# A change to a kernel

A Trainium2 kernel in raw Bass. Each change is traced through the code before it is run; then its result is given, and at the end why.

## The inputs

From the reference program:

~~~python
D_MODEL = 1024
BATCH = 1
SEQ = 1024
DEPTH = 2
DEC_BATCH = 8
DEC_SEQ = 4
PAST_LEN = 256
PAGE_SIZE = 128
N_A_LAYERS = DEPTH // 2
N_B_LAYERS = DEPTH - N_A_LAYERS
N_HEADS = 16
HEAD_DIM = D_MODEL // N_HEADS
CONV_WIDTH = 31
D_FF = 256 * math.ceil(8 * D_MODEL / (3 * 256))
Q_BLOCK = 128
LOGIT_BIAS_INIT = -6.0
RMS_EPS = 1e-6
LN_EPS = 1e-5
kernel_name = 'yoco_conformer_conv_stick_breaking_step'
_drawn_inputs = setup_inputs
def setup_inputs(seed: int = 0) -> dict:
    key = jax.random.key(seed)
    ks = jax.random.split(key, 32)
    f32 = jnp.float32
    n_pages = PAST_LEN // PAGE_SIZE
    n_used = DEC_BATCH * n_pages
    n_phys = n_used + max(1, n_used // 4)
    hd = N_HEADS * HEAD_DIM
    def nrm(k, shape, scale=1.0):
        return jax.random.normal(k, shape, f32) * scale
    page_table = jax.random.permutation(ks[5], n_phys)[:n_used].reshape(DEC_BATCH, n_pages).astype(jnp.int32)
    return {
        'x_prompt': nrm(ks[0], (BATCH, SEQ, D_MODEL)),
        'x_sample': nrm(ks[1], (DEC_BATCH, DEC_SEQ, D_MODEL)),
        'state_conv': nrm(ks[2], (N_A_LAYERS, DEC_BATCH, CONV_WIDTH - 1, D_MODEL), 0.5),
        'cache_k': nrm(ks[3], (n_phys, PAGE_SIZE, N_HEADS, HEAD_DIM)),
        'cache_v': nrm(ks[4], (n_phys, PAGE_SIZE, N_HEADS, HEAD_DIM)),
        'page_table': page_table,
        'norm_mix': 1.0 + nrm(ks[6], (DEPTH, D_MODEL), 0.02),
        'norm_ffn': 1.0 + nrm(ks[7], (DEPTH, D_MODEL), 0.02),
        'conv_w_pw1': nrm(ks[8], (N_A_LAYERS, D_MODEL, 2 * D_MODEL), D_MODEL ** -0.5),
        'conv_b_pw1': nrm(ks[9], (N_A_LAYERS, 2 * D_MODEL), 0.02),
        'conv_w_dw': nrm(ks[10], (N_A_LAYERS, CONV_WIDTH, D_MODEL), CONV_WIDTH ** -0.5),
        'conv_b_dw': nrm(ks[11], (N_A_LAYERS, D_MODEL), 0.02),
        'conv_ln_g': 1.0 + nrm(ks[12], (N_A_LAYERS, D_MODEL), 0.02),
        'conv_ln_b': nrm(ks[13], (N_A_LAYERS, D_MODEL), 0.02),
        'conv_w_pw2': nrm(ks[14], (N_A_LAYERS, D_MODEL, D_MODEL), D_MODEL ** -0.5),
        'conv_b_pw2': nrm(ks[15], (N_A_LAYERS, D_MODEL), 0.02),
        'kv_norm': 1.0 + nrm(ks[16], (D_MODEL,), 0.02),
        'w_kv': nrm(ks[17], (D_MODEL, 2 * hd), D_MODEL ** -0.5),
        'w_q': nrm(ks[18], (N_B_LAYERS, D_MODEL, hd), 0.5 * D_MODEL ** -0.5),
        'w_o': nrm(ks[19], (N_B_LAYERS, hd, D_MODEL), hd ** -0.5),
        'b_logit': LOGIT_BIAS_INIT + nrm(ks[24], (N_B_LAYERS, N_HEADS), 0.5),
        'ffn_w_gate': nrm(ks[20], (DEPTH, D_MODEL, D_FF), D_MODEL ** -0.5),
        'ffn_w_up': nrm(ks[21], (DEPTH, D_MODEL, D_FF), D_MODEL ** -0.5),
        'ffn_w_down': nrm(ks[22], (DEPTH, D_FF, D_MODEL), D_FF ** -0.5),
        'final_norm': 1.0 + nrm(ks[23], (D_MODEL,), 0.02),
    }
def setup_inputs(seed=0):
    import zlib
    import numpy as np
    out = dict(_drawn_inputs(seed))
    spreads = {}
    factors = {'cache_k': 3.433,
     'norm_ffn': 3.001,
     'conv_ln_g': 3.802,
     'conv_ln_b': 4.125,
     'kv_norm': 8.21,
     'w_q': 2.948,
     'final_norm': 8.446,
     'conv_b_pw2': 4.222}
    for name, (base, spread) in spreads.items():
        noise = np.random.default_rng([zlib.crc32(name.encode()), seed]).standard_normal(out[name].shape)
        drawn = base * np.exp(spread * noise) if base else spread * noise
        out[name] = __import__('jax').numpy.asarray(drawn.astype(out[name].dtype))
    for name, factor in factors.items():
        out[name] = (out[name] * factor).astype(out[name].dtype)
    return out
~~~

## The kernel

This version passes the check below. Parts that the changes do not touch are left out, as marked.

~~~python
from contextlib import ExitStack
import numpy as np
import concourse.bass as bass
from concourse import mybir
F32 = mybir.dt.float32
F32R = mybir.dt.float32r
I32 = mybir.dt.int32
ALU = mybir.AluOpType
ACT = mybir.ActivationFunctionType
ds = bass.ds
P = 128
D = 1024
KC = D // P
SEQ = 1024
NB, NQ = 8, 4
NS = NB * NQ
T = SEQ + NS
NTG = 3
TG = T // NTG
PT2 = SEQ - 2 * TG
FC = 2816 // P
NG = FC // 2
H, DH = 16, 64
W = 31
PAD = W - 1
PE_TAPS = 7
LATE_PE_TAPS = (8, 16)
LOOP_CHUNKS = KC - 2
# ... lines 29 to 35 left out
RMS_EPS, LN_EPS = 1e-6, 1e-5
# ... lines 37 to 47 stand in the diff
NPAR = sum(n for _, n in PARAMS)
# ... lines 49 to 56 left out
UNITS = U_FFN1 + 3 * FC
# ... lines 58 to 98 stand in the diff
PAIR_FIRST, FOUR_FIRST = layer_jobs(2), layer_jobs(4)
# ... lines 100 to 103 left out
def tiles_until(jobs, u, tg=NTG - 1):
    return jobs.index((u, tg)) + 1
# ... lines 106 to 111 stand in the diff
    ctx = ExitStack()
    def sem(name):
        return ctx.enter_context(nc.semaphore(name))
    def sb(name, shape, dt=F32, stack=None):
        return (stack or ctx).enter_context(nc.sbuf_tensor(name, shape, dt))
    PASSED[0] = sem("waits_passed")
    x = sb("x", [P, KC, T])
    xh = sb("xh", [P, KC, T], F32R)
    xl = sb("xl", [P, KC, T], F32R)
# ... lines 121 to 125 left out
    mean_w = sb("mean_w", [P, P])
# ... lines 127 to 133 stand in the diff
    lnv = sb("lnv", [P, TG])
    xg = sb("xg", [P, 3, TG])
    q_dec = sb("q_dec", [P, KC, NB, 2 * NQ])
    with ExitStack() as r:
        cv = sb("cv", [P, KC, T], F32, r)
        us = sb("us", [P, KC, NB, SLOT], F32, r)
        ub = sb("ub", [P, PAD + SEQ], F32, r)
    with ExitStack() as r:
# ... lines 142 to 166 stand in the diff
        kn = sb("kn", [P, KC, NS], F32, r)
        vnew = sb("vnew", [NS, D], F32, r)
        b_dec = sb("b_dec", [1, QT], F32, r)
        one_row = sb("one_row", [1, P], F32, r)
# ... lines 171 to 189 stand in the diff
        off[name] = o
# ... lines 191 to 195 left out
    def tgs(tg):
        return slice(tg * TG, (tg + 1) * TG)
# ... lines 198 to 204 left out
    consts = sem("consts")
    const_steps = sem("const_steps")
    class Norm:
        def __init__(self, name):
            self.sq = sem(name + "_sq")
            self.ssq = sem(name + "_ssq")
            self.ms = sem(name + "_ms")
            self.ln = sem(name + "_ln")
            self.rstd = sem(name + "_rstd")
            self.xg = sem(name + "_xg")
            self.hi = sem(name + "_hi")
            self.ready = sem(name + "_ready")
    n_mix0, n_ffn0, n_kv, n_ffn1, n_fin = (Norm(n) for n in ("mix0", "ffn0", "kv", "ffn1", "fin"))
    class Requant:
        def __init__(self, name):
            self.rstd = None
            self.xg, self.hi, self.ready = sem(name + "_xg"), sem(name + "_hi"), sem(name + "_ready")
# ... lines 222 to 224 left out
        sig = sem("glu_sig")
        out = sem("glu_out")
        diag = sem("conv_diag")
# ... lines 228 to 235 left out
        sq = sem("ln_sq")
        sqr = sem("ln_sqr")
        ln = sem("ln_ln")
        rstd = sem("ln_rstd")
        y = sem("ln_y")
        act = sem("ln_act")
        hi = sem("ln_hi")
# ... lines 243 to 246 left out
        def __init__(self, index):
            self.base = index * NTG * KC
# ... lines 249 to 258 left out
    class Ffn:
        up = sem("ffn_up")
        silu = sem("ffn_silu")
        mul = sem("ffn_mul")
        hi = sem("ffn_hi")
        lo = sem("ffn_lo")
        down = sem("ffn_down")
        add = sem("ffn_add")
        def __init__(self, index):
            self.hidden = index * FC * NTG
            self.outs = index * NG * KC * NTG
    f0, f1 = Ffn(0), Ffn(1)
    class Att:
# ... lines 272 to 290 stand in the diff
    class Dec:
        k_in = [sem(f"kp_in{i}") for i in range(4)]
        v_in = [sem(f"vp_in{i}") for i in range(4)]
# ... lines 294 to 298 left out
        clip = sem("dec_clip")
        exp = sem("dec_exp")
        ln = sem("dec_ln")
        s = sem("dec_s")
        s_mask = sem("dec_s_mask")
        cum = sem("dec_cum")
# ... lines 305 to 307 left out
        o_hi = sem("dec_o_hi")
        o_lo = sem("dec_o_lo")
# ... lines 310 to 312 left out
    def _(sp):
# ... lines 314 to 321 left out
        for n in range(2):
# ... lines 323 to 357 stand in the diff
        sp.dma_start(b_dec[:], bias_dec).then_inc(Dec.new_in, 16)
        sp.wait_ge(Dec.page_in, 16)
# ... lines 360 to 371 left out
    def _(pool):
# ... lines 373 to 380 left out
        pool.affine_select(out=ident[:], in_=ident[:], compare_op=ALU.not_equal, fill=1.0, base=0,
                           pattern=[[-1, P]], channel_multiplier=1).then_inc(consts, 1)
        pool.affine_select(out=neg_tri[:], in_=neg_tri[:], compare_op=ALU.is_ge, fill=0.0, base=0,
                           pattern=[[-1, P]], channel_multiplier=1).then_inc(consts, 1)
# ... lines 385 to 400 left out
        def decode_conv(part, chunks):
# ... lines 402 to 408 left out
            for k in range(W):
# ... lines 410 to 415 left out
                pool.tensor_tensor(acc, tap, bias if k == 0 else acc, ALU.add).then_inc(Glu.dec, 1)
        decode_conv(0, slice(0, DEC_SPLIT))
        decode_conv(1, slice(DEC_SPLIT, KC))
        pool.wait_ge(Glu.dec, 4 * W)
# ... lines 420 to 453 stand in the diff
            for n, (base, pat, mul) in enumerate((
# ... lines 455 to 467 left out
    def _(act):
# ... lines 469 to 471 left out
        for tg in range(NTG):
            act.dma_start(x[:, :, tgs(tg)], x_t[:, tgs(tg)].rearrange("(c p) t -> p c t", p=P)).then_inc(x_in[tg], 16)
        act.dma_start(par[:], params).then_inc(par_in, 16)
        act.dma_start(us[:], conv_state).then_inc(us_in, 16)
# ... lines 476 to 482 stand in the diff
        def inv_rms(n, tg, bank):
            if tg:
                act.wait_ge(n.rstd, tg)
# ... lines 486 to 489 left out
        def split_norm(n, tg):
            for c in range(KC):
                j = tg * KC + c
                act.wait_ge(n.xg, j + 1)
                act.activation(xh[:, c, tgs(tg)], xg[:, j % 3], ACT.Copy).then_inc(n.hi, 1)
        def norm(n, bank_of):
            table(LN_EXP_SET)
            for tg in range(NTG):
# ... lines 498 to 504 stand in the diff
                square(n_mix0, tg * KC + c, x[:, c, tgs(tg)])
# ... lines 506 to 508 left out
        def conv_chunk(it, u):
            c = it * 2 + u
            taps = pe_taps(c)
            wait_alone(act, Glu.taps, c + 1)
            for k in range(taps):
                mm = act.activation(diag(k), ident[:], ACT.Copy, scale=pcol("w_dw", c * W + (W - taps + k)))
            mm.then_inc(Glu.diag, 1)
            for tg in range(NTG):
                j = it * (2 * NTG) + (u * NTG + tg)
                act.wait_ge(Glu.done, j + 1)
                wait_alone(act, Glu.out, j + 3)
                act.activation(sq[:, tg % 2], B[tg][:, 0:TG], ACT.Sigmoid, bias=pcol("b_pw1", c + KC))\
                   .then_inc(Glu.sig, 1)
            wait_alone(act, Glu.out, it * (2 * NTG) + (u * NTG + 3 + NTG))
            act.dma_start(u_tail[ds(c, 1)].rearrange("a p n -> (a p) n"), ubs[u][:, SEQ:SEQ + PAD])\
               .then_inc(Glu.saved[u], 16)
            wait_alone(act, Glu.taps, c + 2)
            for h in range(2):
                ins = act.activation(cv[:, ds(c, 1), h * QT:(h + 1) * QT].rearrange("p a t -> p (a t)"), DN[h][:],
                                     ACT.Identity, bias=pcol("b_dw", c))
            ins.then_inc(Glu.init, 1)
# ... lines 530 to 570 left out
        def ffn(f, n_next):
            def tile(it, jj, cc, parity, tg):
                j = it * 6 + (f.hidden + jj)
                act.wait_ge(f.up, j + 1)
# ... lines 575 to 581 stand in the diff
            group(0, 0, FIRST_GROUP_JOBS)
# ... lines 583 to 633 left out
        for j, (c, tg) in enumerate(PAIR_LAST):
# ... lines 635 to 642 left out
        for tg in range(NTG):
            split_norm(n_mix1, tg)
        store_values(KC - 2)
# ... lines 646 to 681 stand in the diff
            act.wait_ge(Dec.exp, n + 1)
            act.activation(ds_sb[0:rows, i], ds_sb[0:rows, i], ACT.Ln, bias=1.0).then_inc(Dec.ln, 1)
        for n, (i, rows) in enumerate(((2, NS), (1, P), (0, P))):
# ... lines 685 to 696 left out
        for tg in range(NTG):
            inv_rms(n_fin, tg, B[tg])
        for tg in range(NTG):
            for c in range(KC):
                act.wait_ge(n_fin.xg, tg * KC + c + 1)
                act.dma_start(y_t[c * P:(c + 1) * P, tgs(tg)], x[:, c, tgs(tg)]).then_inc(y_out, 16)
        act.wait_ge(y_out, 16 * NTG * KC)
    @block.vector
# ... lines 705 to 719 stand in the diff
            v.wait_ge(n.sq, base + (jj + 1))
            v.wait_ge(n.ssq, base + (jj + 2))
            v.tensor_tensor(ssq[:, tgs(tg)], ssq[:, tgs(tg)], sq[:, jj % 2], ALU.add).then_inc(n.ssq, 1)
# ... lines 723 to 737 left out
        for tg in range(NTG):
# ... lines 739 to 741 left out
        for tg in range(NTG):
# ... lines 743 to 825 left out
        for tg in range(NTG):
            normalise(n_ffn0, "g_ffn0", tg)
        def ffn(f, n_next):
# ... lines 829 to 840 stand in the diff
                    for tg in range(NTG):
# ... lines 842 to 862 left out
        for tg in range(NTG):
# ... lines 864 to 872 left out
        for c, tg in PAIR_FIRST:
# ... lines 874 to 884 left out
        for tg in range(NTG):
# ... lines 886 to 889 left out
        for c, tg in PAIR_FIRST:
            stage_lo(l_q, c, tg)
            if tg == NTG - 1:
                for e in range(2):
# ... lines 894 to 940 stand in the diff
        for n, (i, rows) in enumerate(((2, NS), (1, P), (0, P))):
            v.wait_ge(Dec.ln, n + 1)
            v.tensor_tensor(ds_sb[0:rows, i], Z[i][0:rows, :], ds_sb[0:rows, i], ALU.max).then_inc(Dec.s, 1)
        v.wait_ge(Dec.o_hi, 2)
        for e in range(2):
            rows = slice(DH * e, DH * e + DH)
            v.tensor_tensor(xl[rows, :, SEQ:T].rearrange("p c (b q) -> p c b q", q=NQ),
# ... lines 948 to 953 stand in the diff
        ffn(f1, n_fin)
        for tg in range(NTG):
            v.wait_ge(n_fin.rstd, tg + 1)
            for c in range(KC):
                v.scalar_tensor_tensor(out=x[:, c, tgs(tg)], in0=x[:, c, tgs(tg)], scalar=pcol("g_final", c),
                                       in1=rstd[:, tgs(tg)], op0=ALU.mult, op1=ALU.mult).then_inc(n_fin.xg, 1)
    @block.tensor
    def _(pe):
# ... lines 962 to 970 stand in the diff
        def unit_ready(u):
            pe.wait_ge(w_split, u + (1 + RAW))
        def project(slot, tg, bank, done, release, ready=None):
            out = bank[:, 0:TG]
            first = True
# ... lines 976 to 990 left out
        def linear(l, first_unit, jobs, ready, after=None):
# ... lines 992 to 1001 left out
        for tg in range(NTG):
            mean_square(n_mix0, tg, A[tg], (tg + 1) * KC)
        def conv_chunk(it, u):
            unit_ready(it * 4 + 2 * u)
            unit_ready(it * 4 + (2 * u + 1))
            for tg in range(NTG):
                pe.wait_ge(Glu.out, it * (2 * NTG) + (u * NTG + tg + 1))
                ready = (n_mix0.ready, tg * KC) if u == 0 else None
                project(2 * u, tg, A[tg], None, tg == 0, ready)
                project(2 * u + 1, tg, B[tg], Glu.done, tg == NTG - 1)
            taps = pe_taps(it * 2 + u)
            pe.wait_ge(Glu.diag, it * 2 + (u + 1))
            pe.wait_ge(Glu.out, it * (2 * NTG) + (u * NTG + NTG + 3))
            for h in range(2):
                for k in range(taps):
# ... lines 1017 to 1027 stand in the diff
            if c == 0 or c == DEC_SPLIT:
                pe.wait_ge(Glu.dec, 2 * W if c == 0 else 4 * W)
            for tg in range(NTG):
                mm = pe.matmul(A[tg][:, 0:TG], mean_w[:], cv[:, c, tgs(tg)], start=(c == 0), stop=(c == KC - 1))
                if c == KC - 1:
                    mm.then_inc(Glu.mean, 1)
        for tg in range(NTG):
# ... lines 1035 to 1049 left out
        def ffn(f, first_unit, n_in, n_next):
            def gate_up(it, unit, parity, ready):
                jobs = GROUP_JOBS if ready is None else FIRST_GROUP_JOBS
                for jj, (cc, tg) in enumerate(jobs):
# ... lines 1054 to 1060 stand in the diff
                    project(s + 1, tg, B[jj % 3], f.up, tg == NTG - 1)
            def down_tile(s, parity, c, tg, n, it, release):
                pe.wait_ge(f.add, it * 24 + (f.outs + n + 1))
                first = True
                for kk in range(2):
                    w = slice(((c % 4) * 2 + kk) * P, ((c % 4) * 2 + kk + 1) * P)
                    for i, (a, b) in enumerate(((wh, hh), (wh, hl), (wl, hh))):
                        mm = pe.matmul(DN[n % 2][:, 0:TG], a[:, s + c // 4, w], b[:, 2 * parity + kk, tgs(tg)],
                                       start=first, stop=(kk == 1 and i == 2))
                        if first and release:
                            mm.then_inc(w_done, 1)
# ... lines 1072 to 1078 stand in the diff
                    for tg in range(NTG):
                        down_tile(s, parity, c, tg, c * NTG + tg, it, c % 4 == 0 and tg == 0)
# ... lines 1081 to 1087 stand in the diff
                down(it * 2, base + 4, s0, 0)
                gate_up(it * 2 + 2, base + 6, 0, None)
                down(it * 2 + 1, base + 10, (s0 + 2) % RING, 1)
# ... lines 1091 to 1097 stand in the diff
                    down_tile(s0, 0, c, tg, tg * KC + c, NG - 1, release)
# ... lines 1099 to 1103 left out
        def turn(c):
            pe.wait_ge(l_v.out, l_v.base + 6 + tiles_until(PAIR_LAST, c))
            for i in range(3):
                n = 3 * c + i
                pe.wait_ge(v_copy, n + 1)
                for b in range(4 * i, min(4 * i + 4, 9)):
                    rows = min(P, T - b * P)
                    mm = pe.transpose(DN[n % 2][0:rows, (b % 4) * P:(b % 4 + 1) * P],
                                      stage[:, c % 2, b * P:b * P + rows], ident[:])
# ... lines 1113 to 1161 stand in the diff
            pe.matmul(Z[i][0:rows, :], one_row[0:1, 0:rows], b_dec[:], start=True, stop=True)
# ... lines 1163 to 1213 left out
def kernel(x_prompt, x_sample, state_conv, cache_k, cache_v, page_table, norm_mix, norm_ffn, conv_w_pw1, conv_b_pw1,
# ... lines 1215 to 1237 left out
    ins = {
# ... lines 1239 to 1241 left out
        "conv_state": state,
# ... lines 1243 to 1249 stand in the diff
    nc = bacc.Bacc("TRN2", target_bir_lowering=False, num_devices=1)
    ins = {name: np.ascontiguousarray(v) for name, v in ins.items()}
# ... lines 1252 to 1265 left out
~~~

## The check

Each version is built for the chip and then run in the instruction-level simulator with its race detector on. The run must end, and the outputs must be finite and agree with the reference within bounds. A version can fail by a data race, a semaphore race, a deadlock, NaN or inf, wrong values, a read of memory that it has not written, or a refusal by the build. The simulator fills memory that was never written with NaN and refuses most reads of bytes that still belong to an earlier tile.

## Change 1, to the kernel above

~~~diff
--- before.py
+++ after.py
@@ -37,11 +37,11 @@
 RAW, RING = 2, 4
 QT = 512
 CLIP = 30.0
-EXP_CLIP = 2.0 ** 60
+MASKED = -1e30
 DEC_SPLIT = 6
-NZ = 6
+NZ = 4
 LEAD = 5
-MASKED = -1e30
+AT_TILES = 3
 LN_EXP_SET = 6
 PARAMS = [("g_mix0", 8), ("g_ffn0", 8), ("g_kv", 8), ("g_mix1", 8), ("g_ffn1", 8), ("g_final", 8),
           ("b_pw1", 16), ("b_dw", 8), ("ln_g", 8), ("ln_b", 8), ("b_pw2", 8), ("w_dw", 8 * W)]
@@ -58,41 +58,31 @@
 UNITS_CONV = U_PW2
 UNITS_ATT = U_O + 2
 assert UNITS % 4 == 0 and UNITS_CONV % 4 == 0 and UNITS_ATT % 4 == 0
-def attention_steps():
-    steps = []
-    for e in range(2):
-        for qt in range(SEQ // QT):
-            top = (qt + 1) * (QT // P) - 1
-            for b in range(top, -1, -1):
-                c0 = max(0, P * (b - qt * (QT // P)))
-                steps.append(dict(e=e, qt=qt, b=b, c0=c0, diag=b >= qt * (QT // P), first=b == top, last=b == 0,
-                                  carry0=min(QT, c0 + P) if b >= qt * (QT // P) else 0))
-    sums = 0
-    for s in steps:
-        sums += not s["first"]
-        s["sums"] = sums
-    return steps
-STEPS = attention_steps()
-NSTEP = len(STEPS)
-NSUM = STEPS[-1]["sums"]
-HSTEP = NSTEP // 2
-QSTEP = QT // P
-def sums_until(t):
-    return STEPS[t]["sums"] + 2 - (0 if t >= 0 else NSUM)
-def attention_slots(eng, stages):
-    for slot in range(-LEAD, 0):
-        for f, lead in stages:
-            if slot + lead >= 0:
-                f(0, slot + lead)
-    with eng.Fori(0, H // 2 - 1) as it:
-        for slot in range(NSTEP):
-            for f, lead in stages:
-                t = slot + lead
-                f(it if t < NSTEP else it + 1, t % NSTEP)
-    for slot in range(NSTEP):
-        for f, lead in stages:
-            if slot + lead < NSTEP:
-                f(H // 2 - 1, slot + lead)
+HEAD_CHUNKS = (
+    ((3, 0, 4),), ((0, 0, 1), (2, 0, 3)), ((5, 2, 4),), ((1, 0, 2), (5, 0, 2)), ((4, 1, 4),), ((6, 3, 4),),
+    ((4, 0, 1), (6, 0, 3)), ((7, 4, 4),), ((7, 0, 4),))
+NCHUNK = len(HEAD_CHUNKS)
+NATT = H * NCHUNK
+PAIR = 2 * NCHUNK
+REST_TILE = {3: 0, 5: 1, 1: 2, 4: 0, 6: 1, 7: 2}
+SMALL_REST = {0: 0, 2: P + 1}
+REST_FREE = {0: -2, 1: -7, 2: -2, 3: 0, 4: 1, 5: 4, 7: 4}
+OUT_CHUNK = {NCHUNK + 3: 0, PAIR - 1: 1}
+class Segment:
+    def __init__(self, qb, low, n, off):
+        self.qb, self.low, self.n = qb, low, n
+        self.off = off
+        self.cols = slice(off, off + n * P)
+        self.first, self.last = low + n == qb + 1, low == 0
+def chunk(g):
+    off, out = 0, []
+    for qb, low, n in HEAD_CHUNKS[g % NCHUNK]:
+        out.append(Segment(qb, low, n, off))
+        off += n * P
+    assert off == QT
+    return out
+def place(g):
+    return g // PAIR, g // NCHUNK % 2, g // NCHUNK
 def layer_jobs(wide):
     return [(u, tg) for tg in range(NTG) for u in range(wide)] + \
            [(u, tg) for u in range(wide, KC) for tg in range(NTG)]
@@ -106,6 +96,9 @@
 def wait_alone(eng, semaphore, value):
     eng.wait_ge(semaphore, value)
     eng.sem_inc(PASSED[0], 1)
+def wait_count(eng, semaphore, count):
+    if count > 0:
+        eng.wait_ge(semaphore, count)
 PASSED = [None]
 def build(nc, x_t, params, wstream, conv_state, cache_kt, cache_v, page_table, bias_row, bias_dec,
           y_t, u_tail, us_tail, k_t, v_nat, k_scr, q_scr):
@@ -127,7 +120,7 @@
     ident = sb("ident", [P, P])
     neg_tri = sb("neg_tri", [P, P])
     neg_one = sb("neg_one", [P, P])
-    neg_tri_r = sb("neg_tri_r", [P, P], F32R)
+    ident_r = sb("ident_r", [P, P], F32R)
     rstd = sb("rstd", [P, T])
     ssq = sb("ssq", [P, T])
     sq = sb("sq", [P, 2, TG])
@@ -142,25 +135,23 @@
         hh = sb("hh", [P, 4, T], F32R, r)
         hl = sb("hl", [P, 4, T], F32R, r)
         sg = sb("sg", [P, 2, TG], F32, r)
-        hf = sb("hf", [P, 2, TG], F32, r)
     with ExitStack() as r:
         stage = sb("stage", [P, 2, T], F32, r)
         stage_h = sb("stage_h", [P, 2, SEQ], F32R, r)
         stage_l = sb("stage_l", [P, 2, SEQ], F32R, r)
         vn = sb("vn", [P, 6, QT], F32, r)
     with ExitStack() as r:
-        sh_sb = sb("sh_sb", [P, 3, QT], F32R, r)
-        sl_sb = sb("sl_sb", [P, 3, QT], F32R, r)
-        a_sb = sb("a_sb", [P, 3, QT], F32, r)
-        neg_stri_r = sb("neg_stri_r", [P, P], F32R, r)
-        ident_r = sb("ident_r", [P, P], F32R, r)
+        s_sb = sb("s_sb", [P, NZ, QT], F32, r)
+        at_sb = sb("at_sb", [P, AT_TILES, QT], F32, r)
+        q1_sb = [sb("q1h_sb", [P, SEQ], F32R, r), sb("q1l_sb", [P, SEQ], F32R, r)]
         mask_r = sb("mask_r", [P, P], F32R, r)
-        sb("gap", [P, 2 * (T - SEQ) + 3 * QT - 3 * P], F32, r)
+        sb("gap", [P, 448], F32, r)
         k_sb = sb("k_sb", [P, 2, SEQ], F32R, r)
         v_sb = sb("v_sb", [P, SEQ // P, 3 * DH], F32, r)
-        qh_sb = sb("qh_sb", [P, SEQ], F32R, r)
-        ql_sb = sb("ql_sb", [P, SEQ], F32R, r)
-        b_sb = sb("b_sb", [P, 2], F32, r)
+        q0_sb = [sb("q0h_sb", [P, SEQ], F32R, r), sb("q0l_sb", [P, SEQ], F32R, r)]
+        b_sb = sb("b_sb", [P, H], F32, r)
+        nb_sb = sb("nb_sb", [P, H], F32, r)
+        zero = sb("zero", [P, 1], F32, r)
     with ExitStack() as r:
         kp = sb("kp", [P, 4, KC, P], F32, r)
         vp = sb("vp", [P, 4, D], F32, r)
@@ -171,19 +162,23 @@
         pages = sb("pages", [1, 2 * NB], I32, r)
         ds_sb = sb("ds_sb", [P, 3, QT], F32, r)
     da_sb = ds_sb
-    def halves(tile):
-        return [tile[:, i * QT:(i + 1) * QT] for i in range(2)]
-    sums = halves(ssq) + halves(xg[:].rearrange("p a t -> p (a t)"))[:1]
-    soft = halves(rstd)
-    strict_src = sq[:, 0, 0:P]
-    mask_src = sq[:, 0, P:2 * P]
+    q_sb = [q0_sb, q1_sb]
+    rest_tiles = [ssq[:], xg[:].rearrange("p a t -> p (a t)"), rstd[:]]
+    small_rest = sq[:].rearrange("p a t -> p (a t)")
+    mask_src = small_rest[:, 2 * TG - P:2 * TG]
+    def rest(seg, first, n):
+        if seg.qb in SMALL_REST:
+            tile, base = small_rest, SMALL_REST[seg.qb]
+        else:
+            tile, base = rest_tiles[REST_TILE[seg.qb]], SEQ - (seg.qb + 1) * P
+        return tile[:, base + first:base + first + n]
     ubs = [ub, ssq]
     diag_memory = (xg[:].rearrange("p a t -> p (a t)"), rstd)
     def diag(k):
         return diag_memory[k // 8][:, k % 8 * P:(k % 8 + 1) * P]
     banks = [ctx.enter_context(nc.psum_tensor(f"bank{i}", [P, 512], F32)) for i in range(8)]
     A, B, DN = banks[0:3], banks[3:6], banks[6:8]
-    Z = banks[0:NZ]
+    Z, TB = banks[0:NZ], banks[NZ:6]
     off = {}
     o = 0
     for name, n in PARAMS:
@@ -272,19 +267,17 @@
         k_in = [sem("k_in0"), sem("k_in1")]
         q_in = [sem("q_in0"), sem("q_in1")]
         v_in = [sem("v_in0"), sem("v_in1")]
+        b_in = sem("b_in")
+        mask_src = sem("mask_src")
+        const = sem("att_const")
         v_zero = sem("v_zero")
         z = sem("z_done")
-        exp = sem("z_exp")
-        clip = sem("z_clipped")
-        ln = sem("z_ln")
-        s = sem("s_done")
-        sum = sem("sum_done")
-        sh = sem("s_hi")
-        sl = sem("s_lo")
-        cum = sem("cum_done")
+        sig = sem("z_sigmoid")
+        keep = sem("z_keep")
+        rest = sem("rest_done")
         a = sem("a_done")
-        const_src = sem("att_const_src")
-        const = sem("att_const")
+        turn = sem("a_turned")
+        at = [sem("at_even"), sem("at_odd")]
         av = sem("av_done")
         o_hi = sem("o_hi")
         o_lo = sem("o_lo")
@@ -323,35 +316,28 @@
             sp.wait_ge(k_stored[n], 5 * 16 * (KC // 2))
         for n in range(6):
             sp.wait_ge(v_stored[n], 16 * (3 * KC // 6))
-        def load_queries(it, e, qt):
-            cols = slice(qt * QT, (qt + 1) * QT)
-            q = q_scr[ds(it * 2 + e, 1), :, :, cols].rearrange("a s d t -> (a s) d t")
-            for out, part in ((qh_sb[0:DH, cols], 0), (qh_sb[DH:P, cols], 0),
-                              (ql_sb[0:DH, cols], 1), (ql_sb[DH:P, cols], 1)):
-                sp.dma_start(out.bitcast(F32), q[part]).then_inc(Att.q_in[qt], 16)
-        def load_pair(it):
-            for e in range(2):
-                head = it * NSTEP + HSTEP * e
-                wait_alone(sp, Att.z, head + HSTEP)
-                sp.dma_start(k_sb[:, e].bitcast(F32), k_scr[ds(it * 2 + e, 1)].rearrange("a s d t -> (a s d) t"))\
-                  .then_inc(Att.k_in[e], 16)
-                wait_alone(sp, Att.z, head + HSTEP + QSTEP)
-                load_queries(it, e, 0)
-                wait_alone(sp, Att.av, head + HSTEP)
-                sp.dma_start(b_sb[:, e:e + 1], bias_row[ds(it * 2 + e, 1), :].rearrange("a p -> p a"))\
-                  .then_inc(Att.v_in[e], 16)
-                sp.dma_start(v_sb[:, :, 2 * DH * e:2 * DH * e + DH],
-                             v_nat[0:SEQ, ds(it * P + DH * e, DH)].rearrange("(b p) d -> p b d", p=P))\
-                  .then_inc(Att.v_in[e], 16)
-                wait_alone(sp, Att.z, head + NSTEP)
-                load_queries(it, e, 1)
+        def load_head(it, e):
+            h, used = 2 * it + e, PAIR * (it - 1) + NCHUNK * (e + 1)
+            wait_count(sp, Att.z, used)
+            sp.dma_start(k_sb[:, e].bitcast(F32), k_scr[h].rearrange("s d t -> (s d) t")).then_inc(Att.k_in[e], 16)
+            for part in range(2):
+                for half in range(2):
+                    sp.dma_start(q_sb[e][part][DH * half:DH * half + DH, :].bitcast(F32), q_scr[h, part])\
+                      .then_inc(Att.q_in[e], 16)
+            wait_count(sp, Att.av, used)
+            sp.dma_start(v_sb[:, :, 2 * DH * e:2 * DH * e + DH],
+                         v_nat[0:SEQ, h * DH:h * DH + DH].rearrange("(b p) d -> p b d", p=P))\
+              .then_inc(Att.v_in[e], 16)
         sp.wait_ge(q_stored[0], 4 * 16)
-        load_pair(0)
+        sp.dma_start(b_sb[:], bias_row).then_inc(Att.b_in, 16)
+        load_head(0, 0)
         for n in range(2):
             sp.wait_ge(q_stored[n], 4 * 16 * (KC // 2))
-        with sp.Fori(0, H // 2 - 1) as it:
-            load_pair(it + 1)
-        sp.wait_ge(Att.o_lo, 2 + 2 * H)
+        load_head(0, 1)
+        for it in range(1, H // 2):
+            for e in range(2):
+                load_head(it, e)
+        sp.wait_ge(Att.o_lo, H)
         sp.dma_start(pages[:], page_table).then_inc(Dec.page_in, 16)
         sp.dma_start(kn[:], k_t[:, SEQ:T].rearrange("(c p) t -> p c t", p=P)).then_inc(Dec.new_in, 16)
         sp.dma_start(vnew[:], v_nat[SEQ:T, :]).then_inc(Dec.new_in, 16)
@@ -420,34 +406,25 @@
         pool.memset(q_dec[:], 0.0).then_inc(q_zero, 1)
         split_units(UNITS_CONV, UNITS_ATT)
         pool.wait_ge(n_kv.ready, NTG * KC)
-        pool.memset(strict_src, -1.0).then_inc(Att.const_src, 1)
-        pool.memset(mask_src, MASKED).then_inc(Att.const_src, 1)
-        pool.wait_ge(Att.const_src, 2)
-        pool.affine_select(out=strict_src, in_=strict_src, compare_op=ALU.is_ge, fill=0.0, base=-1,
-                           pattern=[[1, P]], channel_multiplier=-1).then_inc(Att.const_src, 1)
+        pool.memset(mask_src, MASKED).then_inc(Att.mask_src, 1)
+        pool.wait_ge(Att.mask_src, 1)
         pool.affine_select(out=mask_src, in_=mask_src, compare_op=ALU.is_ge, fill=0.0, base=0,
-                           pattern=[[-1, P]], channel_multiplier=1).then_inc(Att.const_src, 1)
-        def att_s_hi(it, t):
-            s, g = STEPS[t], it * NSTEP + t
-            c0 = s["c0"]
-            if s["first"]:
-                pool.wait_ge(Att.s, g + 3)
-            else:
-                pool.wait_ge(Att.sum, it * NSUM + sums_until(t))
-            wait_alone(pool, Att.cum, g + 2)
-            pool.tensor_copy(sh_sb[:, t % 3, c0:QT], sums[t % 3][:, c0:QT]).then_inc(Att.sh, 1)
-        def att_clip(it, t):
-            s, g = STEPS[t], it * NSTEP + t
-            tile = soft[t % 2][:, s["c0"]:QT]
-            wait_alone(pool, Att.exp, g + 1)
-            pool.tensor_scalar(tile, tile, EXP_CLIP, None, ALU.min).then_inc(Att.clip, 1)
+                           pattern=[[1, P]], channel_multiplier=-1).then_inc(Att.mask_src, 1)
         for n in range(2):
             pool.wait_ge(k_stored[n], 5 * 16 * (KC // 2))
         for n in range(6):
             pool.wait_ge(v_stored[n], 16 * (3 * KC // 6))
         pool.memset(v_sb[:, :, DH:2 * DH], 0.0).then_inc(Att.v_zero, 1)
-        attention_slots(pool, ((att_s_hi, 3), (att_clip, 5)))
-        pool.wait_ge(Att.o_lo, 2 + 2 * H)
+        def att_weights(g):
+            pool.wait_ge(Att.sig, g + 1)
+            pool.wait_ge(Att.rest, g + 1)
+            for seg in chunk(g):
+                tile = s_sb[:, g % NZ, seg.cols]
+                ins = pool.tensor_tensor(tile, rest(seg, seg.low * P + 1, seg.n * P), tile, ALU.mult)
+            ins.then_inc(Att.a, 1)
+        for g in range(NATT):
+            att_weights(g)
+        pool.wait_ge(Att.o_lo, H)
         pool.memset(one_row[:], 1.0).then_inc(Dec.one, 1)
         def dec_mask(done, tile):
             v = tile.rearrange("p (c b e q) -> p c b e q", c=KC, b=NB, e=2)
@@ -476,7 +453,6 @@
         act.sem_inc(Glu.saved[0], 16)
         act.sem_inc(Glu.saved[1], 16)
         act.sem_inc(Ffn.hi, 2)
-        act.sem_inc(Att.a, NZ)
         def square(n, j, tile):
             act.wait_ge(n.ssq, j + 1)
             act.activation(sq[:, j % 2], tile, ACT.Square).then_inc(n.sq, 1)
@@ -498,7 +474,7 @@
                 inv_rms(n, tg, bank_of(tg))
                 split_norm(n, tg)
         act.wait_ge(consts, 7)
-        act.activation(neg_tri_r[:], neg_tri[:], ACT.Copy).then_inc(consts, 1)
+        act.activation(ident_r[:], ident[:], ACT.Copy).then_inc(consts, 1)
         for tg in range(NTG):
             act.wait_ge(x_in[tg], 16)
             for c in range(KC):
@@ -575,7 +551,7 @@
                 act.wait_ge(f.mul, j + 2)
                 act.activation(sg[:, jj % 2], A[jj % 3][:, 0:TG], ACT.Silu).then_inc(f.silu, 1)
                 act.wait_ge(f.mul, j + 4)
-                act.activation(hh[:, 2 * parity + cc, tgs(tg)], hf[:, jj % 2], ACT.Copy).then_inc(f.hi, 1)
+                act.activation(hh[:, 2 * parity + cc, tgs(tg)], B[jj % 3][:, 0:TG], ACT.Copy).then_inc(f.hi, 1)
             def group(it, parity, jobs=GROUP_JOBS):
                 for jj, (cc, tg) in enumerate(jobs):
                     tile(it, jj, cc, parity, tg)
@@ -646,36 +622,30 @@
         store_values(KC - 1)
         act.wait_ge(v_turn, 3 * KC)
         project_out(l_q, None, q_scr, q_stored, float(DH) ** -0.5)
+        def att_sigmoids(g):
+            it, e, h = place(g)
+            act.wait_ge(Att.z, g + 1)
+            wait_count(act, Att.turn, g + 1 - NZ)
+            act.activation(s_sb[:, g % NZ], Z[g % NZ][:], ACT.Sigmoid, bias=b_sb[:, h:h + 1]).then_inc(Att.sig, 1)
+            act.activation(Z[g % NZ][:], Z[g % NZ][:], ACT.Sigmoid, bias=nb_sb[:, h:h + 1], scale=-1.0)\
+               .then_inc(Att.keep, 1)
+        def att_evict(g):
+            act.wait_ge(Att.turn, g + 1)
+            wait_count(act, Att.av, g + 1 - AT_TILES)
+            act.activation(at_sb[:, g % AT_TILES], TB[g % 2][:], ACT.Copy).then_inc(Att.at[0], 1)
+        def att_out(g):
+            it, qt = g // PAIR, OUT_CHUNK[g % PAIR]
+            act.wait_ge(Att.av, g + 1)
+            act.activation(xh[:, it, qt * QT:(qt + 1) * QT], DN[qt][:], ACT.Copy).then_inc(Att.o_hi, 1)
+        act.wait_ge(Att.const, 2)
+        for slot in range(-LEAD, NATT):
+            if 0 <= slot + 1 < NATT and (slot + 1) % 2 == 0:
+                att_evict(slot + 1)
+            if slot + LEAD < NATT:
+                att_sigmoids(slot + LEAD)
+            if slot >= 0 and slot % PAIR in OUT_CHUNK:
+                att_out(slot)
         table(LN_EXP_SET)
-        def att_exp(it, t):
-            s, g = STEPS[t], it * NSTEP + t
-            c0, e = s["c0"], s["e"]
-            if t % HSTEP == 0:
-                act.wait_ge(Att.v_in[e], it * 32 + 32)
-            act.wait_ge(Att.z, g + 1 + NSTEP)
-            act.wait_ge(Att.s, g + 1)
-            act.activation(soft[t % 2][:, c0:QT], Z[t % NZ][:, c0:QT], ACT.Exp, bias=b_sb[:, e:e + 1])\
-               .then_inc(Att.exp, 1)
-        def att_ln(it, t):
-            s, g = STEPS[t], it * NSTEP + t
-            tile = soft[t % 2][:, s["c0"]:QT]
-            act.wait_ge(Att.clip, g + 1)
-            act.activation(tile, tile, ACT.Ln, bias=1.0).then_inc(Att.ln, 1)
-        def att_weights(it, t):
-            s, g = STEPS[t], it * NSTEP + t
-            c0, e = s["c0"], s["e"]
-            act.wait_ge(Att.cum, g + 4)
-            act.wait_ge(Att.av, g - 2 + NSTEP)
-            act.activation(a_sb[:, t % 3, c0:QT], Z[t % NZ][:, c0:QT], ACT.Exp, bias=b_sb[:, e:e + 1])\
-               .then_inc(Att.a, 1)
-        def att_out(it, t):
-            s, g = STEPS[t], it * NSTEP + t
-            if s["last"]:
-                rows = slice(DH * s["e"], DH * s["e"] + DH)
-                cols = slice(s["qt"] * QT, (s["qt"] + 1) * QT)
-                wait_alone(act, Att.av, g + 1 + NSTEP)
-                act.activation(xh[rows, ds(it, 1), cols], DN[s["qt"]][rows, :], ACT.Copy).then_inc(Att.o_hi, 1)
-        attention_slots(act, ((att_weights, 1), (att_ln, 4), (att_exp, 5), (att_out, 0)))
         for n, (i, rows) in enumerate(((2, NS), (1, P), (0, P))):
             act.wait_ge(Dec.clip, n + 1)
             act.activation(ds_sb[0:rows, i], ds_sb[0:rows, i], ACT.Exp).then_inc(Dec.exp, 1)
@@ -705,15 +675,11 @@
     def _(v):
         v.sem_inc(Glu.out, 3)
         v.sem_inc(Glu.conv, 2 * CONV_OPS)
-        v.sem_inc(Att.s, 2)
-        v.sem_inc(Att.sl, 3)
-        v.sem_inc(Att.sum, 2)
         v.sem_inc(Lin.out, 6)
         v.sem_inc(v_copy, 2)
-        v.sem_inc(Att.o_lo, 2)
         v.sem_inc(Ffn.mul, 3)
         v.sem_inc(Ffn.add, 2)
-        v.sem_inc(Ffn.lo, 2)
+        v.sem_inc(Ffn.lo, 3)
         def clear_ssq(n):
             v.memset(ssq[:], 0.0).then_inc(n.ssq, 2)
         def add_square(n, tg, jj, base=0):
@@ -829,12 +795,12 @@
             def group(it, parity, jobs=GROUP_JOBS):
                 for jj, (cc, tg) in enumerate(jobs):
                     j = it * 6 + (f.hidden + jj)
+                    hidden = B[jj % 3][:, 0:TG]
                     v.wait_ge(f.silu, j + 1)
-                    v.wait_ge(f.lo, j + 1)
-                    v.tensor_tensor(hf[:, jj % 2], B[jj % 3][:, 0:TG], sg[:, jj % 2], ALU.mult).then_inc(f.mul, 1)
+                    v.tensor_tensor(hidden, hidden, sg[:, jj % 2], ALU.mult).then_inc(f.mul, 1)
                     v.wait_ge(f.hi, j + 3)
                     slot = 2 * parity + cc
-                    v.tensor_tensor(hl[:, slot, tgs(tg)], hf[:, jj % 2], hh[:, slot, tgs(tg)].bitcast(F32),
+                    v.tensor_tensor(hl[:, slot, tgs(tg)], hidden, hh[:, slot, tgs(tg)].bitcast(F32),
                                     ALU.subtract).then_inc(f.lo, 1)
             def down(it):
                 for c in range(KC):
@@ -894,47 +860,47 @@
                     rows = slice(DH * e, DH * e + DH)
                     v.tensor_copy(q_dec[rows, c, :, NQ * e:NQ * e + NQ],
                                   stage[rows, c % 2, SEQ:T].rearrange("p (b q) -> p b q", q=NQ)).then_inc(q_bd, 1)
-        def att_max(it, t):
-            s, g = STEPS[t], it * NSTEP + t
-            c0, e = s["c0"], s["e"]
-            v.wait_ge(Att.ln, g + 1)
-            v.wait_ge(Att.sl, g + 1)
-            v.wait_ge(Att.sum, it * NSUM + sums_until(t - 2))
-            v.scalar_tensor_tensor(out=sums[t % 3][:, c0:QT], in0=Z[t % NZ][:, c0:QT], scalar=b_sb[:, e:e + 1],
-                                   in1=soft[t % 2][:, c0:QT], op0=ALU.add, op1=ALU.max).then_inc(Att.s, 1)
-        def att_s_lo(it, t):
-            s, g = STEPS[t], it * NSTEP + t
-            c0 = s["c0"]
-            v.wait_ge(Att.sh, g + 1)
-            v.wait_ge(Att.cum, g + 2)
-            v.tensor_tensor(sl_sb[:, t % 3, c0:QT], sums[t % 3][:, c0:QT], sh_sb[:, t % 3, c0:QT].bitcast(F32),
-                            ALU.subtract).then_inc(Att.sl, 1)
-        def att_sum(it, t):
-            s, g = STEPS[t], it * NSTEP + t
-            if s["first"]:
-                return
-            cols = slice(s["carry0"], QT)
-            v.wait_ge(Att.s, g + 3)
-            if not STEPS[t - 1]["first"]:
-                v.wait_ge(Att.sum, it * NSUM + sums_until(t - 1))
-            v.tensor_tensor(sums[t % 3][:, cols], sums[(t - 1) % 3][:, cols], sums[t % 3][:, cols], ALU.add)\
-             .then_inc(Att.sum, 1)
-        def att_out(it, t):
-            s = STEPS[t]
-            if s["last"]:
-                rows = slice(DH * s["e"], DH * s["e"] + DH)
-                cols = slice(s["qt"] * QT, (s["qt"] + 1) * QT)
-                v.wait_ge(Att.o_hi, it * 4 + (2 * s["e"] + s["qt"] + 1))
-                v.tensor_tensor(xl[rows, ds(it, 1), cols].rearrange("p a t -> p (a t)"), DN[s["qt"]][rows, :],
-                                xh[rows, ds(it, 1), cols].bitcast(F32).rearrange("p a t -> p (a t)"), ALU.subtract)\
-                 .then_inc(Att.o_lo, 1)
+        def att_rest(g):
+            head = place(g)[2]
+            v.wait_ge(Att.keep, g + 1)
+            if g % NCHUNK in REST_FREE:
+                wait_count(v, Att.a, NCHUNK * head + REST_FREE[g % NCHUNK])
+            for seg in chunk(g):
+                if not seg.first:
+                    v.wait_ge(Att.rest, g)
+                initial = 1.0 if seg.first else rest(seg, (seg.low + seg.n) * P, 1)
+                ins = v.tensor_tensor_scan(rest(seg, seg.low * P, seg.n * P)[:, ::-1], Z[g % NZ][:, seg.cols][:, ::-1],
+                                           zero[:].to_broadcast([P, seg.n * P]), initial, ALU.mult, ALU.add)
+            ins.then_inc(Att.rest, 1)
+        def att_evict(g):
+            v.wait_ge(Att.turn, g + 1)
+            wait_count(v, Att.av, g + 1 - AT_TILES)
+            v.tensor_copy(at_sb[:, g % AT_TILES], TB[g % 2][:]).then_inc(Att.at[1], 1)
+        def att_out(g):
+            it, qt = g // PAIR, OUT_CHUNK[g % PAIR]
+            cols = slice(qt * QT, (qt + 1) * QT)
+            v.wait_ge(Att.o_hi, 2 * it + qt + 1)
+            v.tensor_tensor(xl[:, it, cols], DN[qt][:], xh[:, it, cols].bitcast(F32), ALU.subtract)\
+             .then_inc(Att.o_lo, 1)
         for n in range(2):
             v.wait_ge(q_stored[n], 4 * 16 * (KC // 2))
-        v.wait_ge(Att.const_src, 4)
-        v.tensor_copy(neg_stri_r[:], strict_src).then_inc(Att.const, 1)
-        v.tensor_copy(mask_r[:], mask_src).then_inc(Att.const, 1)
-        v.tensor_copy(ident_r[:], ident[:]).then_inc(Att.const, 1)
-        attention_slots(v, ((att_s_lo, 3), (att_max, 4), (att_sum, 4), (att_out, 0)))
+        v.wait_ge(Att.mask_src, 2)
+        v.tensor_copy(mask_r[:], mask_src)
+        v.memset(zero[:], 0.0)
+        for tile in rest_tiles:
+            v.memset(tile[:, SEQ:SEQ + 1], 1.0)
+        for qb, base in SMALL_REST.items():
+            v.memset(small_rest[:, base + (qb + 1) * P:base + (qb + 1) * P + 1], 1.0)
+        v.wait_ge(Att.b_in, 16)
+        v.tensor_scalar(nb_sb[:], b_sb[:], -1.0, None, ALU.mult).then_inc(Att.const, 2)
+        v.wait_ge(Att.const, 2)
+        for slot in range(-LEAD, NATT):
+            if 0 <= slot + 1 < NATT and (slot + 1) % 2:
+                att_evict(slot + 1)
+            if 0 <= slot + LEAD - 1 < NATT:
+                att_rest(slot + LEAD - 1)
+            if slot >= 0 and slot % PAIR in OUT_CHUNK:
+                att_out(slot)
         for n, (i, rows) in enumerate(((2, NS), (1, P), (0, P))):
             v.wait_ge(Dec.z, 1)
             v.tensor_scalar(ds_sb[0:rows, i], Z[i][0:rows, :], CLIP, None, ALU.min).then_inc(Dec.clip, 1)
@@ -948,6 +914,7 @@
                             DN[0][rows, :].rearrange("p (c b e q) -> p c b e q", c=KC, b=NB, e=2)[:, :, :, e],
                             xh[rows, :, SEQ:T].bitcast(F32).rearrange("p c (b q) -> p c b q", q=NQ),
                             ALU.subtract).then_inc(Dec.o_lo, 1)
+        v.wait_ge(Att.a, NATT)
         residual(l_o, n_ffn1, None)
         for tg in range(NTG):
             normalise(n_ffn1, "g_ffn1", tg)
@@ -962,9 +929,6 @@
         pe.sem_inc(w_done, RING)
         pe.sem_inc(Glu.sqr, 2)
         pe.sem_inc(Glu.taps, 1)
-        pe.sem_inc(Att.z, NSTEP)
-        pe.sem_inc(Att.av, NSTEP)
-        pe.sem_inc(Att.cum, 3)
         pe.sem_inc(Dec.kz, 4)
         pe.sem_inc(Dec.pv, 4)
         pe.sem_inc(Ffn.down, 1)
@@ -1017,11 +981,9 @@
                     at = h * QT + W - taps + k
                     mm = pe.matmul(DN[h][:], diag(k), ubs[u][:, at:at + QT], start=(k == 0), stop=(k == taps - 1))
             mm.then_inc(Glu.taps, 1)
-        with pe.Fori(0, LOOP_CHUNKS // 2) as it:
+        for it in range(KC // 2):
             conv_chunk(it, 0)
             conv_chunk(it, 1)
-        conv_chunk(LOOP_CHUNKS // 2, 0)
-        conv_chunk(LOOP_CHUNKS // 2, 1)
         pe.wait_ge(Glu.out, 3 + NTG * KC)
         for c in range(KC):
             pe.wait_ge(Glu.conv, conv_ops_before(c + 1) + 2 * CONV_OPS)
@@ -1054,7 +1016,7 @@
                     if tg == 0:
                         unit_ready(unit + 2 * cc)
                         unit_ready(unit + (2 * cc + 1))
-                    pe.wait_ge(f.mul, it * 6 + (f.hidden + jj + 1))
+                    pe.wait_ge(f.lo, it * 6 + (f.hidden + jj + 1))
                     s = (first_slot[parity] + 2 * cc) % RING
                     before_done = jj == 0 or (cc == 1 and jobs[jj - 1] == (0, NTG - 1))
                     project(s, tg, A[jj % 3], None, before_done, (ready, tg * KC) if cc == 0 and ready else None)
@@ -1072,7 +1034,7 @@
                         first = False
                 mm.then_inc(f.down, 1)
             def down(it, unit, s, parity):
-                pe.wait_ge(f.lo, it * 6 + (f.hidden + 8))
+                pe.wait_ge(f.lo, it * 6 + (f.hidden + 9))
                 for c in range(KC):
                     if c % 4 == 0:
                         unit_ready(unit + c // 4)
@@ -1081,7 +1043,7 @@
             s0 = first_unit % RING
             first_slot = {0: s0}
             gate_up(0, first_unit, 0, n_in.ready)
-            with pe.Fori(0, NG // 2) as it:
+            for it in range(NG // 2):
                 base = it * 12 + (first_unit + 4)
                 first_slot = {1: s0, 0: (s0 + 2) % RING}
                 gate_up(it * 2 + 1, base, 1, None)
@@ -1091,7 +1053,7 @@
             unit = first_unit + 3 * FC - 2
             unit_ready(unit)
             unit_ready(unit + 1)
-            pe.wait_ge(f.lo, f.hidden + (NG - 1) * 6 + 8)
+            pe.wait_ge(f.lo, f.hidden + (NG - 1) * 6 + 9)
             for tg in range(NTG):
                 for c in range(KC):
                     release = (tg == 0 and c == 0) or (tg == NTG - 1 and c == KC // 2)
@@ -1113,49 +1075,56 @@
                 mm.then_inc(v_turn, 1)
         linear(l_v, U_V, PAIR_LAST, None, lambda j: turn(j // NTG - 1) if j % NTG == 0 and 0 < j <= 3 * (KC - 2) else None)
         linear(l_q, U_Q, PAIR_FIRST, n_mix1.ready, lambda j: (turn(KC - 2), turn(KC - 1)) if j == 5 else None)
-        def att_z(it, t):
-            s, g = STEPS[t], it * NSTEP + t
-            e, c0 = s["e"], s["c0"]
-            if t % HSTEP == 0:
+        def att_z(g):
+            it, e, h = place(g)
+            if g % NCHUNK == 0:
                 pe.wait_ge(Att.k_in[e], it * 16 + 16)
-            if s["first"]:
-                pe.wait_ge(Att.q_in[s["qt"]], it * 128 + 64 * (e + 1))
+                pe.wait_ge(Att.q_in[e], it * 64 + 64)
+            wait_count(pe, Att.rest, g + 1 - NZ)
+            for seg in chunk(g):
+                out, keys = Z[g % NZ][:, seg.cols], k_sb[:, e, seg.low * P:(seg.low + seg.n) * P]
+                queries = slice(seg.qb * P, (seg.qb + 1) * P)
+                pe.matmul(out, q_sb[e][0][:, queries], keys, start=True, stop=False)
+                mm = pe.matmul(out, q_sb[e][1][:, queries], keys, start=False, stop=True)
+                if seg.first:
+                    mm = pe.matmul(Z[g % NZ][:, seg.cols.stop - P:seg.cols.stop], ident_r[:], mask_r[:], start=False,
+                                   stop=True, skip_group_check=True)
+            mm.then_inc(Att.z, 1)
+        def att_turn(g):
             pe.wait_ge(Att.a, g + 1)
-            keys = slice(s["b"] * P, (s["b"] + 1) * P)
-            cols = slice(s["qt"] * QT + c0, (s["qt"] + 1) * QT)
-            pe.matmul(Z[t % NZ][:, c0:QT], k_sb[:, e, keys], qh_sb[:, cols], start=True, stop=False)
-            mm = pe.matmul(Z[t % NZ][:, c0:QT], k_sb[:, e, keys], ql_sb[:, cols], start=False, stop=True)
-            if s["diag"]:
-                mm = pe.matmul(Z[t % NZ][:, c0:c0 + P], ident_r[:], mask_r[:], start=False, stop=True,
-                               skip_group_check=True)
-            mm.then_inc(Att.z, 1)
-        def att_cum(it, t):
-            s, g = STEPS[t], it * NSTEP + t
-            c0, cr = s["c0"], s["carry0"]
-            pe.wait_ge(Att.sl, g + 4)
-            for part in (sh_sb, sl_sb):
-                mm = pe.matmul(Z[t % NZ][:, c0:QT], neg_tri_r[:], part[:, t % 3, c0:QT], start=False, stop=True,
-                               skip_group_check=True)
-            if not s["first"]:
-                for part in (sh_sb, sl_sb):
-                    mm = pe.matmul(Z[t % NZ][:, cr:QT], neg_stri_r[:], part[:, (t - 1) % 3, cr:QT], start=False,
-                                   stop=True, skip_group_check=True)
-            mm.then_inc(Att.cum, 1)
-        def att_av(it, t):
-            s, g = STEPS[t], it * NSTEP + t
-            e, c0 = s["e"], s["c0"]
-            if t % HSTEP == 0:
-                pe.wait_ge(Att.v_in[e], it * 32 + 32)
-            if s["first"]:
-                pe.wait_ge(Att.o_lo, it * 4 + (2 * e + s["qt"] + 1))
-            pe.wait_ge(Att.a, g + 1 + NZ)
-            pe.matmul(DN[s["qt"]][:, c0:QT], v_sb[:, s["b"], DH * e:DH * e + P], a_sb[:, t % 3, c0:QT],
-                      start=s["first"], stop=s["last"], skip_group_check=True).then_inc(Att.av, 1)
+            wait_count(pe, Att.at[g % 2], g // 2)
+            for b in range(QT // P):
+                cols = slice(b * P, (b + 1) * P)
+                mm = pe.transpose(TB[g % 2][:, cols], s_sb[:, g % NZ, cols], ident[:])
+            mm.then_inc(Att.turn, 1)
+        def att_av(g):
+            it, e, h = place(g)
+            if g % NCHUNK == 0:
+                pe.wait_ge(Att.v_in[e], it * 16 + 16)
+            if g % PAIR == 0:
+                wait_count(pe, Att.o_lo, 2 * it - 1)
+            elif g % PAIR == 2:
+                wait_count(pe, Att.o_lo, 2 * it)
+            pe.wait_ge(Att.at[g % 2], g // 2 + 1)
+            for seg in chunk(g):
+                out = DN[seg.qb // 4][:, seg.qb % 4 * P:(seg.qb % 4 + 1) * P]
+                for b in range(seg.n):
+                    mm = pe.matmul(out, v_sb[:, seg.low + b, DH * e:DH * e + P],
+                                   at_sb[:, g % AT_TILES, seg.off + b * P:seg.off + (b + 1) * P],
+                                   start=(g % PAIR in (0, 2) and b == 0),
+                                   stop=(e == 1 and seg.last and b == seg.n - 1), skip_group_check=True)
+            mm.then_inc(Att.av, 1)
         pe.wait_ge(consts, 8)
         pe.wait_ge(l_q.out, l_q.base + 6 + NTG * KC)
         pe.wait_ge(Att.v_zero, 1)
-        pe.wait_ge(Att.const, 3)
-        attention_slots(pe, ((att_z, 5), (att_cum, 2), (att_av, 0)))
+        pe.wait_ge(Att.const, 2)
+        for slot in range(-LEAD, NATT):
+            if 0 <= slot + 1 < NATT:
+                att_turn(slot + 1)
+            if slot + LEAD < NATT:
+                att_z(slot + LEAD)
+            if slot >= 0:
+                att_av(slot)
         pe.wait_ge(Dec.new_in, 48)
         pe.wait_ge(Dec.one, 1)
         for i, rows in ((0, P), (1, P), (2, NS)):
@@ -1243,7 +1212,7 @@
         "cache_kt": cache_k.reshape(n_phys, P, KC, P).transpose(0, 3, 2, 1),
         "cache_v": cache_v.reshape(n_phys, P, D),
         "page_table": page_table.reshape(1, 2 * NB),
-        "bias_row": np.broadcast_to(b_logit[0][:, None], (H, P)),
+        "bias_row": np.broadcast_to(b_logit[0][None, :], (P, H)),
         "bias_dec": np.broadcast_to(b_logit[0].reshape(KC, 1, 2, 1), (KC, NB, 2, NQ)).reshape(1, QT),
     }
     outs = {"y_t": (D, T), "u_tail": (KC, P, PAD), "us_tail": (P, KC, NB, SLOT), "k_t": (D, T), "v_nat": (T, D)}
~~~

### Trace

1. The diff in order:
- Constants: `NZ` 6→4, `AT_TILES=3`, `MASKED` moved, `EXP_CLIP` gone.
- `STEPS` becomes `HEAD_CHUNKS`: 9 chunks of 512 key columns per head, 144 in all.
- SBUF: `neg_tri_r` becomes `ident_r`. `hf` goes. The attention region becomes `s_sb`, `at_sb`, `q1_sb`, `mask_r`, `gap`, `k_sb`, `v_sb`, `q0_sb`, `b_sb`, `nb_sb`, `zero`. Rest tiles lie in `ssq`, `xg`, `rstd`, `sq`.
- PSUM: `Z`=banks 0-3, `TB`=banks 4-5, `DN`=banks 6-7.
- New semaphores: `b_in`, `mask_src`, `const`, `sig`, `keep`, `rest`, `turn`, `at[2]`. Several pre-increments go; `Ffn.lo` goes 2→3.
- SP head loads, Pool mask and weights, ACT sigmoids/eviction/output, DVE scan/eviction/output, PE z/turn/av.
- FFN product in place in `B`; PE waits on `f.lo`; the printed PE conv and FFN loops unrolled; `bias_row` (P,H).

2. Layout, in fp32 elements. Stage region: `stage` 0-2112, `stage_h` to 4160, `stage_l` to 6208, `vn` to 9280. New region: `s_sb` 0-2048, `at_sb` to 3584, `q1` to 5632, `mask_r` to 5760, `gap` to 6208, `k_sb` to 8256, `v_sb` to 9792, `q0` to 11840, then 33 more. The old one ended at 11842, so growth is 124 bytes. `load_head(0, 0)` fills `k_sb`, `q0` and `v_sb`, touching only `vn` bytes, after the `k_stored`/`v_stored` waits. `q1` lies over `stage_h`/`stage_l` and is loaded after both `q_stored` waits of 256. `mask_r` and `s_sb` are written behind the same wait on DVE, and ACT gets it through `act.wait_ge(Att.const, 2)`. The overlays are ordered.

3. FFN. `Ffn.lo` starts at 3. PE for tile j waits `f.lo` ≥ j+1, meaning tile j-3 has finished its lo. That is the last read of B[jj%3]; A was read earlier by Silu. DVE multiplies, ACT copies after `f.mul` ≥ j+4 (3+j+1), DVE subtracts after `f.hi` ≥ j+3. First trip j=0: wait 1, value 3. Group end: 3+6=9, matching `+ 9`. Last group: 66+3=69, matching 60+9. `sg` is rewritten after mul j-2. Only one operand comes from PSUM and the output is 4-byte. Nothing loose here.

4. Does `mask_r` have the right sense? Scores are now [query, key]. `pattern=[[1, P]], channel_multiplier=-1` keeps MASKED where key-query≥0, diagonal included. The old [key, query] form kept key-query≥0, so the strict mask survives transposition. Its source `sq` columns 576-704 miss the small rest area (0-513). The mask matmul adds to the last block of the segment, which is the diagonal block exactly when `seg.first`, and comes before the next segment's `start=True`. By the Trainium skill's PSUM page that later start clears bits, not data.

5. Mathematics. s=sigmoid(z+b); `keep`=sigmoid(-z-b) through `nb_sb` and `scale=-1.0`. The reversed scan gives R[p]=Πkeep[k≥p], and Pool multiplies s[p] by R[p+1]. That is stick breaking. The unit column: large tiles use base SEQ-(qb+1)·128, so position (qb+1)·128 is column 1024, set to 1.0. Small: qb 0 writes 0-127 with one at 128; qb 2 writes 129-512 with one at 513. No scan writes those columns. Chunk coverage: 3; 0,2; 5 high; 1 and 5 low; 4 high; 6 high; 4 and 6 low; 7 high; 7 low. Complete, each 512 wide. Masked keys give s=0, keep=1, finite.

6. Can DVE overwrite a rest tile Pool still reads? `REST_FREE` against last users, as counts of `Att.a`:
- chunk 0: tile 0 last read by previous chunk 6, 9h-2, matches.
- 1: previous chunk 1, 9h-7, matches.
- 2: tile 1, previous chunk 6, 9h-2, matches.
- 3: tile 2, previous chunk 8, 9h, matches.
- 4: tile 0 after chunk 0, 9h+1, matches.
- 5: tile 1 after chunk 3, 9h+4, matches.
- 6, without an entry: qb 4 writes columns 384-511 while chunk 4's weights read from 513; qb 6 writes 128-511 and chunk 5's reads begin at 128+385=513. Disjoint.
- 7: tile 2 after chunk 3, 9h+4, matches.
- 8: columns 0-511, covered by the chunk-3 wait.

The pointer `initial` is a DVE write read back by DVE, which the Trainium skill's VectorE page calls stale without a semaphore; `v.wait_ge(Att.rest, g)` precedes it.

7. Slots. `Z[g%4]`: PE waits `rest` ≥ g-3, so g-4 is scanned, and that follows ACT's `keep`. `s_sb[g%4]`: ACT waits `turn` ≥ g-3. `TB`: turn waits `at` ≥ g//2; g=2 needs 1, g=3 needs 1, g=143 needs 71. `at_sb`: eviction waits `av` ≥ g-2. Pool may increment only on a chunk's second instruction: each core takes instructions in order, so the second's completion on all cores covers the first. ACT reads Z for `s_sb` before overwriting it, and the overwriting activation reads the same `Z[g % NZ][:]` in place.

8. `DN`. `start` fires at g%18=0 (qb 3, bank DN[0]) and 2 (qb 5, DN[1]); other columns find clear bits and overwrite. Head e=1 adds rows 64-127, with zeros from the middle of `v_sb`. DN[0] is complete at 12 (chunk 3 of the odd head), DN[1] at 17; chunks 4-8 write only DN[1]. PE waits `o_lo` ≥ 2it-1 and 2it. it=1: 1 and 2. it=7: 13 and 14. The final total is 16=H, matching SP and Pool. ACT reads a DN bank first, DVE after `o_hi`, so no bank is shared at once. At entry `v_zero` follows `v_stored`, so the turn copies out of DN have ended.

9. Deadlock? Slot s: PE turn(s+1) needs a(s+1), whose rest ran in slot s-3. z(s+5) needs rest(s+1), also s-3. av(s) needs evict(s), slot s-1, which needs turn(s), earlier. ACT sig(s+5) needs z(s+5) and turn(s+1), both before av(s). Out needs av(s). DVE rest(s+4) needs keep from slot s-1; its largest Pool need is a(g-2). Prologue: slot -5 z(0), -4 rest(0), -1 turn(0) and evict(0). Last: slot 143 av(143). No cycle.

10. Loads. Head (1,0) waits z≥9, av≥9 (slot 8); its z runs in slot 13. Head (1,1) waits 18 (slot 17); z(27) runs in slot 22. `q_in` 64 per head from four DMAs, next four issued after the old head's z; a full 64 cannot be mixed.

11. Exit. PE decode waits `Dec.new_in` 48, behind `o_lo` 16, so Z is free. `Att.a` ≥144 precedes `residual`.

12. Unseen: `pe_taps` now receives plain integers below 6 on PE, though `conv_ops_before(c + 1)` already takes such integers. Left-out decode lines might name a removed tile or a high `Z` index. Negative-step slices `[:, ::-1]` suit an engine with signed steps; the Trainium skill does not say whether the builder accepts them.

13. Weighing: every traced count matches its reuse, and no fault was found. The riskiest new access is the DVE scan overwriting a shared rest tile while Pool reads it; `wait_count(v, Att.a, NCHUNK * head + REST_FREE[g % NCHUNK])` closes it. The remaining doubt is a build refusal. The forecast is a pass.

Verdict before the run: it passes the check (chance of passing: 79 in 100).

### Result

The version passed the check. It also gave the right result on a Trainium2 chip.

## Why change 1 passed

A near version was refused by the build:

~~~text
ValueError: Your last dimension for bias_row ap.ap=[[1, 128], [128, 16]] isn't contiguous! This results in O(n) DMAs for 1 element each. Fix or silence with `dma_start(..., allow_slow_non_contiguous=True)` or `with nc.allow_non_contiguous_dma(reason=...)`, which add [1, 1] padding
  line 1225, in kernel: build(nc, *args)
  line 305, in build: @block.sync
  line 332, in _: sp.dma_start(b_sb[:], bias_row.rearrange("h p -> p h")).then_inc(Att.b_in, 16)
~~~

From that version to this one:

~~~diff
--- before.py
+++ after.py
@@ -330,5 +330,5 @@
               .then_inc(Att.v_in[e], 16)
         sp.wait_ge(q_stored[0], 4 * 16)
-        sp.dma_start(b_sb[:], bias_row.rearrange("h p -> p h")).then_inc(Att.b_in, 16)
+        sp.dma_start(b_sb[:], bias_row).then_inc(Att.b_in, 16)
         load_head(0, 0)
         for n in range(2):
@@ -1112,5 +1112,5 @@
                     mm = pe.matmul(out, v_sb[:, seg.low + b, DH * e:DH * e + P],
                                    at_sb[:, g % AT_TILES, seg.off + b * P:seg.off + (b + 1) * P],
-                                   start=(e == 0 and seg.first and b == 0),
+                                   start=(g % PAIR in (0, 2) and b == 0),
                                    stop=(e == 1 and seg.last and b == seg.n - 1), skip_group_check=True)
             mm.then_inc(Att.av, 1)
@@ -1213,5 +1213,5 @@
         "cache_v": cache_v.reshape(n_phys, P, D),
         "page_table": page_table.reshape(1, 2 * NB),
-        "bias_row": np.broadcast_to(b_logit[0][:, None], (H, P)),
+        "bias_row": np.broadcast_to(b_logit[0][None, :], (P, H)),
         "bias_dec": np.broadcast_to(b_logit[0].reshape(KC, 1, 2, 1), (KC, NB, 2, NQ)).reshape(1, QT),
     }
~~~

The build decides on a DMA's last dimension. The near version kept `bias_row` as (H, P) and loaded it with `bias_row.rearrange("h p -> p h")`. The message gives that access pattern as `[[1, 128], [128, 16]]`: the last dimension steps 128 elements, one element per descriptor, so the builder refuses it unless told otherwise. Here the host lays out `np.broadcast_to(b_logit[0][None, :], (P, H))`, and `sp.dma_start(b_sb[:], bias_row)` reads 16 adjacent elements per partition.

That refusal hid a second difference, not run. The near version put `start` on every segment with `e == 0 and seg.first and b == 0`. The Trainium skill's PSUM page says `first_mm` clears the written bits of the whole 2 KiB bank over the quadrants written. In DN[0] the start for qb 1 in chunk 3 would clear the bits of qb 0, 2 and 3. Head e=1 has no start, so its first matmuls there would overwrite head 0's rows. In DN[1] the start for qb 6 would clear qb 4's bits before chunk 6. `start=(g % PAIR in (0, 2) and b == 0)` starts each bank once per pair, in chunks with a single segment; every other column then overwrites once and accumulates after.

The trace in hindsight. The forecast was right. Step 8 decided the riskiest point: one start per bank and pair, with `o_lo` waits 2it-1 and 2it, recounted as 1 and 2 for it=1, and 13 and 14 for it=7. Steps 6, 7 and 9 also recount correctly. Step 1 has one slip: it lists `const` among the new semaphores, but `const = sem("att_const")` stood in the kernel before and is only moved. No later step rests on it. Step 1 lists `bias_row` (P,H), but no step tests the contiguity of its DMA, the point that stopped the near version. Step 12 rested on left-out lines and a guess about `[:, ::-1]`; the pass settles that the builder accepts the reversed slices and that `pe_taps` takes plain integers.

To carry over. When a change loads a small table in a new orientation, check that the DMA's last dimension is contiguous on the DRAM side. When several accumulation groups share a PSUM bank across heads, count the starts per bank, since each clears the written bits of the whole bank on the quadrants it writes.
